# A change to a kernel

A Trainium2 kernel in raw Bass. Each change is traced through the code before it is run; then its result is given, and at the end why.

## The inputs

From the reference program:

~~~python
D_MODEL = 1024
BATCH = 1
SEQ = 512
DEPTH = 1
DEC_BATCH = 8
DEC_SEQ = 8
PAST_LEN = 512
PAGE_SIZE = 128
D_MIX = D_MODEL
C_POOL = D_MIX // 2
POOL_WINDOWS = (2, 4, 8, 16)
POOL_GC = C_POOL // len(POOL_WINDOWS)
POOL_HIST = max(POOL_WINDOWS) - 1
D_ATT = D_MIX - C_POOL
HEAD_DIM = 64
N_HEADS = D_ATT // HEAD_DIM
IDX_HEADS = 8
IDX_DIM = 64
TOPK_MAX = 256
N_BUCKETS = 32
MAX_DISTANCE = 128
D_FF = 4 * D_MODEL
Q_BLOCK = 128
EPS = 1e-6
OFF_Q = C_POOL
OFF_K = OFF_Q + D_ATT
OFF_V = OFF_K + D_ATT
OFF_QI = OFF_V + D_ATT
OFF_KI = OFF_QI + IDX_HEADS * IDX_DIM
OFF_WI = OFF_KI + IDX_DIM
D_IN = OFF_WI + IDX_HEADS
kernel_name = "hybrid_pool_dsa_decoder_step"
_drawn_inputs = setup_inputs
def setup_inputs(seed: int = 0) -> dict:
    key = jax.random.key(seed)
    ks = jax.random.split(key, 24)
    f32 = jnp.float32
    n_pages = PAST_LEN // PAGE_SIZE
    n_phys = (DEC_BATCH * n_pages * 5) // 4
    nrm = lambda k, shape, s: jax.random.normal(k, shape, f32) * s
    page_table = jax.random.permutation(ks[0], n_phys)[:DEC_BATCH * n_pages]
    page_table = page_table.reshape(DEC_BATCH, n_pages).astype(jnp.int32)
    return {
        "x_prompt": nrm(ks[1], (BATCH, SEQ, D_MODEL), 1.0),
        "x_sample": nrm(ks[2], (DEC_BATCH, DEC_SEQ, D_MODEL), 1.0),
        "cache_k": nrm(ks[3], (DEPTH, n_phys, PAGE_SIZE, N_HEADS, HEAD_DIM), 1.0),
        "cache_v": nrm(ks[4], (DEPTH, n_phys, PAGE_SIZE, N_HEADS, HEAD_DIM), 1.0),
        "cache_kidx": nrm(ks[5], (DEPTH, n_phys, PAGE_SIZE, IDX_DIM), 1.0),
        "state_pool": nrm(ks[6], (DEPTH, DEC_BATCH, POOL_HIST, C_POOL), 1.0),
        "page_table": page_table,
        "c_prompt": nrm(ks[7], (BATCH, D_MODEL), 1.0),
        "c_sample": nrm(ks[8], (DEC_BATCH, D_MODEL), 1.0),
        "rel_bias": nrm(ks[9], (N_BUCKETS, N_HEADS), 0.5),
        "ada_w": nrm(ks[10], (DEPTH, D_MODEL, 6 * D_MODEL), 0.3 * D_MODEL ** -0.5),
        "ada_b": nrm(ks[11], (DEPTH, 6 * D_MODEL), 0.02),
        "ln1_pre": 1.0 + nrm(ks[12], (DEPTH, D_MODEL), 0.05),
        "ln1_post": 1.0 + nrm(ks[13], (DEPTH, D_MODEL), 0.05),
        "ln2_pre": 1.0 + nrm(ks[14], (DEPTH, D_MODEL), 0.05),
        "ln2_post": 1.0 + nrm(ks[15], (DEPTH, D_MODEL), 0.05),
        "w_in": nrm(ks[16], (DEPTH, D_MODEL, D_IN), D_MODEL ** -0.5),
        "pool_w": nrm(ks[17], (DEPTH, len(POOL_WINDOWS), POOL_GC, POOL_GC), POOL_GC ** -0.5),
        "pool_scale": 1.0 + nrm(ks[18], (DEPTH, C_POOL), 0.1),
        "w_out": nrm(ks[19], (DEPTH, D_MIX, D_MODEL), D_MIX ** -0.5),
        "w_ff1": nrm(ks[20], (DEPTH, D_MODEL, D_FF), D_MODEL ** -0.5),
        "w_ff2": nrm(ks[21], (DEPTH, D_FF, D_MODEL), D_FF ** -0.5),
    }
def setup_inputs(seed=0):
    import zlib
    import numpy as np
    out = dict(_drawn_inputs(seed))
    spreads = {}
    factors = {'ln1_post': 3.843, 'ln2_pre': 3.854, 'ln2_post': 4.048}
    for name, (base, spread) in spreads.items():
        noise = np.random.default_rng([zlib.crc32(name.encode()), seed]).standard_normal(out[name].shape)
        drawn = base * np.exp(spread * noise) if base else spread * noise
        out[name] = __import__('jax').numpy.asarray(drawn.astype(out[name].dtype))
    for name, factor in factors.items():
        out[name] = (out[name] * factor).astype(out[name].dtype)
    return out
~~~

## The kernel

This version passes the check below. Parts that the changes do not touch are left out, as marked.

~~~python
from contextlib import ExitStack
import numpy as np
import concourse.bass as bass
from concourse import mybir
F32 = mybir.dt.float32
F32R = mybir.dt.float32r
I32 = mybir.dt.int32
ALU = mybir.AluOpType
ACT = mybir.ActivationFunctionType
AX_X = mybir.AxisListType.X
D = 1024
KC = D // 128
TP = 512
NT = TP // 128
# ... lines 15 to 18 left out
H, HD = 8, 64
# ... lines 20 to 49 left out
def constants():
# ... lines 51 to 60 left out
    for bp in range(4):
# ... lines 62 to 68 left out
        sel_p[32 * j, :] = 1.0
        for b in range(DB):
            sel_s[32 * j + 1 + b, b * DS:(b + 1) * DS] = 1.0
    sel_p[9, :] = sel_s[9, :] = 1.0
    parts["sel_t"], parts["sel_p"], parts["sel_s"] = sel_t, sel_p, sel_s
    parts["fold"] = np.concatenate([np.eye(TS), np.eye(TS)])
    heads = np.zeros((128, 64)); step = np.zeros((128, 64))
    for h in range(H):
        heads[h, h * DS:(h + 1) * DS] = 1.0
        for t in range(DS):
            step[h * DS + t, t::DS] = step[64 + h * DS + t, t::DS] = 1.0
    parts["heads"], parts["step"] = heads, step
    inv = np.zeros((128, 4, 16))
    for g, w in enumerate(WINDOWS):
        inv[:, g, :] = 1.0 / np.minimum(np.arange(16) + 1, w)
    parts["invcnt"] = inv.reshape(128, 64)
    new = np.zeros((128, 8))
    for b in range(DB):
        for t in range(DS):
            new[b * DS + t, t + 1:] = NEG
    parts["newmask"] = new
    at, spans = 0, {}
    for k, v in parts.items():
# ... lines 92 to 104 stand in the diff
    return p
PIECES = plan_pieces()
AT = {key: n for n, key in enumerate(PIECES)}
SPLIT = [n for n, key in enumerate(PIECES) if key[0] != "ada"]
NTH = {n: x for x, n in enumerate(SPLIT)}
POOL_LOW = (AT[("u", 0)], AT[("u", 1)])
DVE_LOW = {n: x for x, n in enumerate(n for n in SPLIT if n not in POOL_LOW)}
ADA_NTH = {key[1]: x for x, key in enumerate(key for key in PIECES if key[0] == "ada")}
COL0 = {"qi": OFF_QI, "k": OFF_K, "q": OFF_Q, "u": 0}
ADA_ROW = {i: (i if i < 8 else i - 12 if 12 <= i < 20 else i - 8 if i < 12 else i - 16) for i in range(24)}
def two_on(kind, i):
    return SPLIT[NTH[AT[(kind, i)]] + 2] + 1
def piece_shape(kind):
    if kind in ("ada", "v", "wo", "w2"):
        return 4, 512
    return {"kiwi": (KC, 136), "poolw": (NG, 128)}.get(kind, (KC, 256))
def plan_norms():
    squares = [(0, t) for t in range(NT + 1)] + [(1, t, 0) for t in range(NT + 1)]
    roots = [(0, t) for t in range(NT + 1)]
    for j in range(NT + 2):
        if j <= NT:
            squares.append((1, LATE[j], 1))
            roots.append((1, LATE[j]))
        if j:
            squares.append((2, LATE[j - 1]))
            roots.append((2, LATE[j - 1]))
    squares += [(3, t, 0) for t in range(NT + 1)] + [(3, t, 1) for t in LATE]
# ... lines 132 to 138 stand in the diff
    def take(key, bank):
        count[bank] += 1
        use[key] = (bank, count[bank])
    take("cT", 3)
    take("rowsT", 7)
    take(("ada", 1), 0), take(("ada", 5), 1), take(("ada", 3), 2), take(("ada", 7), 2)
    take(("modT", 0, 0), 3), take(("modT", 0, 1), 3)
    for kc in range(KC):
        take(("hT", 0, kc), 4 + (kc if kc < 4 else kc % 2))
    take(("hTS", 0), 3)
    for i in range(2):
        take(("qi", 2 * i), 6 * i), take(("qi", 2 * i + 1), 6 * i + 1), take(("qiR", i), 2), take(("qiS", i), 2)
    take("ki", 0), take("kw", 1), take("kiR", 2), take("kiS", 3), take("kiwi", 4)
    take("wiT", 4), take("wiR", 5)
    take("biasrow", 6)
    for t in range(1, NT):
        for h in range(H):
            take(("ix", t, h), (3 if h // 2 % 2 == 0 else 6) + h % 2)
    for bp in range(4):
        take(("kxT", bp), 5)
# ... lines 159 to 165 stand in the diff
        take(("uo", g), 3 + g % 2)
    for t in range(NT + 1):
        take(("kout", t), 5 + t % 3)
    for t in range(NT + 1):
        take(("v", t), 3 + t)
    for g in range(NG):
        take(("pm", g), g % 2), take(("pmS", g), 2)
    for n in range(NT * H + 4):
        if n < NT * H:
            take(("lg", n), 3 + n % 2)
        if n >= 5 and n % 2 == 1:
# ... lines 177 to 184 stand in the diff
        for c in range(4):
            take(("KT", b, c), (4 * b + c) % 3)
    for bp in range(4):
        take(("lgS", bp), 3), take(("lgSn", bp), 4)
        take(("pTS", bp), 5), take(("pTSn", bp), 6)
        take(("pvR", bp), 7), take(("pvS", bp), 6)
    take(("gP", 0, 0), 0), take(("gP", 0, 1), 1), take(("gS", 0), 2)
    for nh in range(2):
        for t in range(NT + 1):
            take(("wo", nh, t), LATE_BANK[t] if nh else 3 + t)
    take(("hTS", 1), 3)
    for kc in range(KC):
        take(("hT", 1, kc), 4 - kc % 2)
    take(("gP", 1, 0), 5), take(("gP", 1, 1), 6), take(("gS", 1), 7)
    for f in range(QF):
        for i in range(4):
            for u in range(4):
                take(("w1", 8 * f + 2 * i + u // 2, u % 2), (4 * i + u) % 3)
        for nh in range(2):
            for t in range(NT + 1):
                take(("w2", f, nh, t), LATE_BANK[t] if nh and f == QF - 1 else 3 + t)
    return use
USE = plan_banks()
def raw_slot(n):
    return EARLY_SLOT[n] if n < len(EARLY_SLOT) else n % NRAW
def last_use(kind, i):
# ... lines 211 to 214 left out
    return {"ada": ("ada", i), "kiwi": "kiR", "v": ("v", NT - 1), "poolw": ("pmS", NG - 1)}.get(kind) or {
        "wo": ("wo", i // 2, NT), "w2": ("w2", i // 4, i % 4 // 2, NT)}[kind]
def build_program(nc, a, o, spans):
    ctx = ExitStack()
    with ctx:
# ... lines 220 to 340 left out
        S = Signals()
# ... lines 342 to 380 left out
        ada = a["ada_w"][0].rearrange("(c p) n -> p c n", p=128)
# ... lines 382 to 390 left out
        N_AT = NT * H
# ... lines 392 to 399 left out
        def turned_out(out, hh):
            first = out[64 * hh:64 * hh + 64, 16 * hh:16 * hh + DS]
            return bass.AP(tensor=first.tensor, offset=first.offset, ap=[list(first.ap[0]), [32, 4], [128 + DS, 2], [1, DS]])
# ... lines 403 to 410 left out
        def low_done(eng, n):
            if n in POOL_LOW:
                eng.wait_ge(S["pool_side_low"], POOL_LOW.index(n) + 1)
# ... lines 414 to 421 left out
        def ada_read(eng, i):
            if i % 2:
                full(eng, ("ada", i))
# ... lines 425 to 427 left out
        def _(sp):
            def load_piece(n):
                kind, i = PIECES[n]
                before = [m for m in range(n) if raw_slot(m) == raw_slot(n)]
                if before and PIECES[before[-1]][0] == "ada":
# ... lines 433 to 439 left out
                if kind == "ada":
                    x = 512 * (i // 2)
                    sp.dma_start(v, ada[:, half, x:x + 512]).then_inc(s, 16)
                elif kind == "v":
                    sp.dma_start(v, w_in[:, half, OFF_V:OFF_QI]).then_inc(s, 16)
                elif kind in COL0:
                    x = COL0[kind] + 256 * i
                    sp.dma_start(v, w_in[:, :, x:x + 256]).then_inc(s, 16)
                elif kind == "kiwi":
                    sp.dma_start(v[:, :, 0:64], w_in[:, :, OFF_KI:OFF_WI]).then_inc(s, 16)
                    sp.dma_start(v[:, :, 64:128], w_in[:, :, OFF_KI:OFF_WI]).then_inc(s, 16)
                    sp.dma_start(v[:, :, 128:136], w_in[:, :, OFF_WI:D_IN]).then_inc(s, 16)
                elif kind == "poolw":
                    sp.dma_start(v, a["pool_w"][0].rearrange("g p n -> p g n")).then_inc(s, 16)
                elif kind == "wo":
                    nh = i // 2
                    sp.dma_start(v, w_o[:, half, 512 * nh:512 * nh + 512]).then_inc(s, 16)
                elif kind == "w1":
                    sp.dma_start(v, w_1[:, :, 256 * i:256 * i + 256]).then_inc(s, 16)
                else:
                    f, nh, k = i // 4, i % 4 // 2, 4 * (i % 2)
                    sp.dma_start(v, w_2[:, 8 * f + k:8 * f + k + 4, 512 * nh:512 * nh + 512]).then_inc(s, 16)
            sp.dma_start(c_in[0:1, :], a["c_prompt"]).then_inc(S["c_in_landed"], 16)
            sp.dma_start(c_in[1:9, :], a["c_sample"]).then_inc(S["c_in_landed"], 16)
            sp.dma_start(cst[:], a["consts"]).then_inc(S["consts_in"], 16)
            sp.dma_start(x_in[:, 0:NT, :], xp).then_inc(S["x_landed"], 16)
            sp.dma_start(x_in[0:TS, NT, :], xs).then_inc(S["x_landed"], 16)
            for n in range(AT[("k", 0)]):
# ... lines 468 to 474 stand in the diff
            def load_page(b, g, cache, rooms, landed):
                x = b % len(rooms)
                sp.dma_start(rooms[x][:, g, :], cache[bass.ds(page[b * NPG + g], 1)].rearrange("o p n -> (o p) n"))\
                    .then_inc(landed[x], 16)
            def load_pages(b, cache, rooms, landed):
# ... lines 480 to 488 stand in the diff
            full(sp, ("lg", N_AT - 1))
            load_pages(2, ck, k_rooms, k_page_in)
            for b in range(2):
                load_pages(b, cv, v_rooms, v_page_in)
            load_piece(AT[("wo", 0)])
            full(sp, ("KT", 0, 3))
            load_pages(3, ck, k_rooms, k_page_in)
            load_pages(2, cv, v_rooms, v_page_in)
            for b in (4, 5, 6):
                full(sp, ("KT", b - 3, 3))
                load_pages(b, ck, k_rooms, k_page_in)
            full(sp, ("pv", N_AT // 2 - 1))
            load_pages(3, cv, v_rooms, v_page_in)
            full(sp, ("pvR", 0))
            for b in (4, 5):
                load_pages(b, cv, v_rooms, v_page_in)
            load_piece(AT[("wo", 1)])
            full(sp, ("KT", 4, 3))
            load_pages(7, ck, k_rooms, k_page_in)
            full(sp, ("pvR", 1))
            for b in (6, 7):
                load_pages(b, cv, v_rooms, v_page_in)
            for n in range(AT[("wo", 0)] + 2, len(PIECES)):
# ... lines 512 to 524 left out
        def _(pool):
# ... lines 526 to 611 left out
            evacuated(pool, ("ada", 11))
            pool.dma_start(mod_rows[9:10, 0:1024], a["ada_b"][:, 2048:3072]).then_inc(S["bias_in"], 16)
            evacuated(pool, ("ada", 23))
            pool.dma_start(mod_rows[9:10, 1024:2048], a["ada_b"][:, 5120:6144]).then_inc(S["bias_in"], 16)
            evacuated(pool, ("qS", 1))
            evacuated(pool, ("lg", N_AT - 2))
            evacuated(pool, ("lg", N_AT - 1))
# ... lines 619 to 642 left out
        def _(pe):
# ... lines 644 to 669 left out
            def modulation(i):
                n = AT[("ada", i)]
                pe.wait_ge(raw_landed[raw_slot(n)], landed_at[n])
                r = raw_piece(n).rearrange("p (c n) -> p c n", c=4)
                if i % 2 == 0:
                    mod_bank[0] = claim(("ada", i + 1))
                out = mod_bank[0]
                for k4 in range(4):
                    last = mm(out[32 * k4:32 * k4 + 32, :], c_pad[:, 4 * (i % 2) + k4, :], r[:, k4, :],
                              i % 2 == 0, i % 2 == 1)
                if i % 2:
                    done(last, ("ada", i))
                else:
                    last.then_inc(S["ada_half"], 1)
            def turned_quarter(out, g, first=0):
                evacuated(pe, ("ada", first + 2 * g + 1))
# ... lines 686 to 698 left out
            def keep_busy(bank, n):
                for _ in range(n):
                    mm(psum[bank][:, :], cc("ident"), cst[:, 0:512], True, True)
            keep_busy(5, 6)
            modulation(0)
            keep_busy(5, 1)
            modulation(1)
            pe.wait_ge(S["small_in"], 96)
            done(turn(claim("rowsT")[:, 0:52], rows_in[:, :], 52), "rowsT")
            keep_busy(5, 1)
            modulation(4)
            keep_busy(5, 1)
            modulation(5)
# ... lines 712 to 718 left out
            modulation(2)
# ... lines 720 to 755 left out
            def project(kind, i, between=lambda: None):
                hi, lo, both = piece(kind, i)
                for j in range(2):
                    k = (kind, 2 * i + j)
                    done(chunk_p(claim(k)[:, :], hi, lo, slice(128 * j, 128 * j + 128)), k)
                    if j == 0:
                        fold_pending()
                        between()
                done(rows_s(claim((kind + "R", i))[:, :], both), (kind + "R", i))
                pending.append((kind, i))
# ... lines 766 to 775 left out
            def index_queries():
                hi0, lo0, both0 = piece("qi", 0)
                outs0 = [claim(("qi", j)) for j in range(2)]
                for kc in range(4):
                    list(rows_chunk(outs0, hi0, lo0, kc))
                    if kc == 0:
                        modulation(3)
# ... lines 783 to 786 left out
                modulation(6)
                hi1, lo1, both1 = piece("qi", 1)
                outs1 = [claim(("qi", 2 + j)) for j in range(2)]
                for kc in range(4):
                    list(rows_chunk(outs1, hi1, lo1, kc))
                    if kc == 0:
                        modulation(7)
# ... lines 794 to 871 left out
                for g in range(NPG):
                    two = kidx_pages[:, 2 * NPG * bp + 2 * g:2 * NPG * bp + 2 * g + 2, :].rearrange("p b d -> p (b d)")
                    last = turn(out[:, 128 * g:128 * g + 128], two, 128)
                done(last, ("kxT", bp))
            def more_projections():
                yield from project_steps("k", 1)
                yield from project_steps("q", 0)
            beside = more_projections()
            turn_kidx(0)
            for bp in range(4):
                evacuated(pe, ("kxT", bp))
                x = 512 * (bp % 2)
                out = claim(("ixS", bp))
                for b2 in range(2):
                    r = slice(64 * b2, 64 * b2 + 64)
                    last = mm(out[r, :], qi_s[r, bp, :], kx_t[r, x:x + 512], True, True)
                done(last, ("ixS", bp))
                out = claim(("ixSn", bp))
                for b2 in range(2):
                    r, b = slice(64 * b2, 64 * b2 + 64), 2 * bp + b2
                    last = mm(out[r, 0:DS], qi_s[r, bp, :], ki_s[r, b * DS:(b + 1) * DS], True, True)
                done(last, ("ixSn", bp))
                steps(beside, 4)
# ... lines 895 to 900 stand in the diff
                evacuated(pe, ("ixS", bp))
                last1 = mm(sc[0:TS, :], wi_b[:, bp, :], rows[:, bp % 2, 0:PAST], bp == 0, bp == 3)
                last2 = mm(scn[0:TS, 0:DS], wi_b[:, bp, :], rows[:, bp % 2, PAST:LS], bp == 0, bp == 3)
                if bp == 3:
                    done(last1, "scS")
                    done(last2, "scSn")
                else:
                    last2.then_inc(S["relu_used"], 1)
            def by_token(kind, first, name, x_hi, x_lo, x_s, f=None, between=None):
                outs = []
                for half in range(2):
                    hi, lo, _ = piece(kind, first + half)
                    if f is not None:
                        pe.wait_ge(S["w1_done"], 8 * f + 4 * (half + 1))
                        pe.wait_ge(S["w1s_done"], 8 * f + 4 * (half + 1))
                    for t in LATE if kind == "v" and half else range(NT + 1):
                        if half == 0:
                            outs.append(claim(name + (t,)))
                        for k4 in range(4):
                            k = 4 * half + k4
                            if t < NT:
                                tok = slice(128 * t, 128 * t + 128)
                                mm(outs[t][:, :], x_hi[:, k, tok], hi[:, k4, :], k == 0, False)
# ... lines 924 to 933 left out
                            between(t)
                    if half == 0:
                        last.then_inc(S["half_done"], 1)
            def by_token_late(kind, first, name, x_hi, x_lo, x_s):
                outs = {}
                for tiles in ((NT, 0), (1,), (2,), (3,)):
                    for half in range(2):
                        hi, lo, _ = piece(kind, first + half)
                        for t in tiles:
                            if half == 0:
                                outs[t] = claim(name + (t,))
                            for k4 in range(4):
                                k = 4 * half + k4
                                if t < NT:
                                    tok = slice(128 * t, 128 * t + 128)
                                    mm(outs[t][:, :], x_hi[:, k, tok], hi[:, k4, :], k == 0, False)
                                    mm(outs[t][:, :], x_hi[:, k, tok], lo[:, k4, :], False, False)
                                    last = mm(outs[t][:, :], x_lo[:, k, tok], hi[:, k4, :], False, k == 7)
                                else:
                                    mm(outs[t][:, :], x_s[:, k, :], hi[:, k4, :], k == 0, False)
                                    last = mm(outs[t][:, :], x_s[:, k, :], lo[:, k4, :], False, k == 7)
                            if half == 1:
                                done(last, name + (t,))
# ... lines 957 to 964 stand in the diff
                last = turn(out[:, 120 * g:120 * g + 120], hist_in[:, 128 * g:128 * g + 128], 120)
            done(last, "hist")
            project("u", 1)
            def turn_keys():
                evacuated(pe, ("k", 3))
                evacuated(pe, ("kS", 1))
                pe.wait_ge(S["ident_ok"], 1)
                for t in range(NT + 1):
                    out = claim(("kout", t))
                    for c in range(4):
                        y = out[:, 128 * c:128 * c + 128]
                        if t < NT:
                            mm(y, k_hi[:, c, 128 * t:128 * t + 128], ident_r[:, :], True, False)
                            last = mm(y, k_lo[:, c, 128 * t:128 * t + 128], ident_r[:, :], False, True)
                        else:
                            last = turn(y[0:TS, :], k_s[:, c, :], 128)
                    done(last, ("kout", t))
            def turn_channels(g):
                out = claim(("uo", g))
                turn(out[:, 0:128], u_t[:, g, 16 + TP - 128:16 + TP], 128)
                done(turn(out[0:TS, 128:256], new_u[:, TS * g:TS * g + TS], 128), ("uo", g))
            def first_channels():
                evacuated(pe, ("u", 1))
                evacuated(pe, ("uS", 0))
# ... lines 989 to 995 stand in the diff
                turn_channels(g)
            turn_keys()
            def pool_maps(g):
                if g == NG:
                    return
                hi, lo, _ = piece("poolw", 0)
                pe.wait_ge(S["pool_lo"], g + 1)
                wh, wl = hi[:, g, :], lo[:, g, :]
                for key, cols in ((("pm", g), slice(0, TP)), (("pmS", g), slice(TP, TP + TS))):
                    out = claim(key)[:, 0:cols.stop - cols.start]
                    mm(out, wh, pt_hi[:, cols], True, False)
                    mm(out, wh, pt_lo[:, cols], False, False)
                    done(mm(out, wl, pt_hi[:, cols], False, True), key)
            by_token("v", 0, ("v",), act_hi, act_lo, act_s, between=pool_maps)
            evacuated(pe, ("q", 3))
            def turn_pages(b, blocks=range(4)):
                pe.wait_ge(k_page_in[b % 3], 16 * NPG * (b // 3 + 1))
                for c in blocks:
                    out = claim(("KT", b, c))
                    for g in range(NPG):
                        last = turn(out[:, 128 * g:128 * g + 128], k_rooms[b % 3][:, g, 128 * c:128 * c + 128], 128)
                    done(last, ("KT", b, c))
            for n in range(N_AT + 4):
                if n == N_AT + 3:
                    turn_pages(0, range(3))
                if n == 2:
                    evacuated(pe, ("pmS", NG - 1))
                    keep_busy(2, 2)
                if n < N_AT and n % 2 == 0:
                    t, c = n // H, n % H // 2
                    L = 128 * (t + 1)
                    two_heads([("lg", n), ("lg", n + 1)], q_hi, q_lo, lambda r, c: k_hi[r, c, 0:L],
                              lambda r, c: k_lo[r, c, 0:L], c, slice(128 * t, 128 * t + 128), L)
                if n >= 5 and n % 2 == 1:
                    p = (n - 5) // 2
                    t, c = 2 * p // H, 2 * p % H // 2
                    if p == 0:
                        evacuated(pe, ("v", NT - 1))
                    evacuated(pe, ("pT", 2 * p))
                    evacuated(pe, ("pT", 2 * p + 1))
                    out = claim(("pv", p))[:, 0:256].rearrange("p (x n) -> p x n", x=2)
                    v = slice(128 * c, 128 * c + 128)
                    for kb in range(t + 1):
                        ph, pl = pair_probs(turned_hi, p, kb), pair_probs(turned_lo, p, kb)
                        mm(out, qiv_hi[:, kb, v], ph, kb == 0, False)
                        mm(out, qiv_hi[:, kb, v], pl, False, False)
                        last = mm(out, qiv_lo[:, kb, v], ph, False, kb == t)
                    done(last, ("pv", p))
                if 2 <= n <= N_AT + 1:
                    m = n - 2
                    pe.wait_ge(S["probs_ok"], m + 1)
                    out = claim(("pT", m))
# ... lines 1048 to 1055 stand in the diff
            turn_pages(0, range(3, 4))
            turn_pages(1)
            pe.wait_ge(S["padded"], 16)
            pe.wait_ge(S["chosen"], NT)
            evacuated(pe, ("kS", 1))
            def sample_logits(bp):
                out, new = claim(("lgS", bp)), claim(("lgSn", bp))
                ex = expand[:, 128 * bp:128 * bp + 128]
                mm(out[:, :], ex, score_s[:, 0:PAST], True, False)
                mm(new[:, 0:DS], ex, score_s[:, PAST:LS], True, False)
                for b2 in range(2):
                    for c in range(4):
                        b = 2 * bp + b2
                        evacuated(pe, ("KT", b, c))
                        last1 = mm(out[32 * c:32 * c + 32, :], q_pad[:, c, b, :], k_t[:, b2, c, :], False, b2 == 1)
                for b2 in range(2):
                    for c in range(4):
                        b = 2 * bp + b2
                        last2 = mm(new[32 * c:32 * c + 32, 0:DS], q_pad[:, c, b, :], k_s[:, c, b * DS:(b + 1) * DS], False, b2 == 1)
                done(last1, ("lgS", bp))
                done(last2, ("lgSn", bp))
            def turn_sample_probs(bp):
                pe.wait_ge(S["prob_new"], bp + 1)
# ... lines 1079 to 1136 left out
            evacuated(pe, ("pv", N_AT // 2 - 1))
            evacuated(pe, ("pvS", 3))
            by_token("wo", 0, ("wo", 0), act_hi, act_lo, act_s)
            by_token_late("wo", 2, ("wo", 1), act_hi, act_lo, act_s)
# ... lines 1141 to 1177 left out
            keep_busy(2, 2)
# ... lines 1179 to 1196 left out
        def piece_used(eng, pk):
# ... lines 1198 to 1200 left out
            elif kind == "wo" and i % 2 == 0:
# ... lines 1202 to 1207 left out
        def _(act):
# ... lines 1209 to 1265 left out
            def modulation(i):
                out = full(act, ("ada", i))
                if i in (13, 9):
                    full(act, ("modT", 0, 1) if i == 13 else ("modT", 1, 3))
                x = 256 * (ADA_ROW[i] - 1)
                free(run(mod_rows[:, x:x + 512], out[:, :]), ("ada", i))
# ... lines 1272 to 1276 left out
            modulation(1)
            free(run(rows_t[:, :], full(act, "rowsT")[:, 0:52]), "rowsT")
            modulation(5)
            hi_until(AT[("qi", 0)] + 1)
            turned_hidden(0, range(4))
            modulation(3)
            hi_until(AT[("qi", 1)] + 1)
            modulation(7)
            turned_hidden(0, range(4, KC))
            def pair_rows(kind, i):
                free(run(halves, full(act, (kind + "R", i))[:, :]), (kind + "R", i))
                hi_until(two_on(kind, i))
# ... lines 1289 to 1349 left out
                    k_chunk(2, full(act, ("k", 2)))
                    k_tail(0, full(act, ("kS", 0)))
                if bp == 2:
                    k_chunk(3, full(act, ("k", 3)))
                    pair_rows("k", 1)
                if bp == 3:
                    q_chunk(0, full(act, ("q", 0)))
                    k_tail(1, full(act, ("kS", 1)))
            q_chunk(1, full(act, ("q", 1)))
            pair_rows("q", 0)
            q_tail(0, full(act, ("qS", 0)))
            staged = [0]
            def stage_copy(out, r):
                n = staged[0]
                if n >= 2:
                    act.wait_ge(stage_out[n % 2], 16 * (n // 2))
                staged[0] += 1
                return n, run(stage[0:r, n % 2, :], out)
            def store(n, r, dst):
                act.dma_start(dst, stage[0:r, n % 2, :]).then_inc(stage_out[n % 2], 16)
            def heads(x):
                return x.rearrange("p h d -> p (h d)")
            def u_chunk(g, out):
# ... lines 1373 to 1378 stand in the diff
                         out[:, 0:2 * TS].rearrange("p (a b t) -> p a b t", a=2, b=DB)), ("uS", i))
            def last_rows(g):
                out = full(act, ("uo", g))
                run(near[64:128, 0, 128 * g:128 * g + 128], out[64:128, 0:128])
                free(run(near[0:TS, 0, 128 * g:128 * g + 128], out[0:TS, 128:256]), ("uo", g))
            pair("u", 0, u_chunk, u_tail)
# ... lines 1385 to 1390 stand in the diff
            pair_rows("q", 1)
            for g in range(2, NG):
                last_rows(g)
            for t in range(NT + 1):
                r = rows_of(t)
                n, ins = stage_copy(full(act, ("kout", t))[0:r, :], r)
                free(ins, ("kout", t))
                evacuated(act, ("kout", t))
                store(n, r, heads(o["k_p"][0, 0, 128 * t:128 * t + 128]) if t < NT
                      else o["k_s"][0].rearrange("b t h d -> (b t) (h d)"))
            q_tail(1, full(act, ("qS", 1)))
            hi_until(AT[("v", 1)] + 1)
            for g in range(NG):
                act.wait_ge(S["pooled"], g + 1)
                src = u_t[:, g, :]
                if g >= 1:
                    full(act, ("pmS", g - 1))
                run(pt_hi[:, 0:TP], src[:, 16:16 + TP])
                run(pt_hi[:, TP:TP + TS].rearrange("p (b t) -> p b t", b=DB),
                    src[:, 16 + TP:].rearrange("p (b s) -> p b s", b=DB)[:, :, SEG - DS:]).then_inc(S["pool_hi"], 1)
                if g == 0:
                    hi_until(AT[("poolw", 0)] + 1)
                    act.wait_ge(S["half_done"], 1)
# ... lines 1414 to 1425 left out
            hi_until(AT[("v", 1)] + 3)
            run(soft[:, 0, 0:1], zero1[:, :], ACT.Exp)
            for n in range(N_AT + 5):
                if n >= 6 and n % 2 == 0:
                    out = full(act, ("pv", (n - 6) // 2))
                    for m in (n - 6, n - 5):
                        t, h = m // H, m % H
                        r = slice(64 * (h % 2), 64 * (h % 2) + 64)
                        run(act_hi[r, 4 + h // 2, 128 * t:128 * t + 128], head_output(out, m)).then_inc(S["o_hi"], 1)
                if n < N_AT:
                    L = 128 * (n // H + 1)
                    evacuated(act, ("lg", n))
                    run(probs[:, n % 3, 0:L], probs[:, n % 3, 0:L], ACT.Exp, bias=soft[:, n % 3, 1:2], scale=-1.0,
                        accum_out=soft[:, n % 3, 2:3]).then_inc(S["exps"], 1)
                if 2 <= n <= N_AT + 1:
                    m = n - 2
                    L = 128 * (m // H + 1)
                    out = full(act, ("pT", m))
                    if m == 0:
                        for k in (staged[0], staged[0] + 1):
                            act.wait_ge(stage_out[k % 2], 16 * (k // 2))
                    if m >= 3:
                        full(act, ("pv", (m - 3) // 2))
# ... lines 1449 to 1457 stand in the diff
                if b >= 2:
                    full(act, ("lgS", b // 2 - 1))
                free(run(k_t[:, b % 2, c, :], out[:, :]), ("KT", b, c))
            for b in range(2):
                keep_keys(b, 0), keep_keys(b, 2)
            def sample_exp(bp):
                evacuated(act, ("lgSn", bp))
                run(rows[:, bp % 2, 0:LS], rows[:, bp % 2, 0:LS], ACT.Exp, bias=soft[:, bp % 2, 1:2], scale=-1.0,
                    accum_out=soft[:, bp % 2, 2:3]).then_inc(S["exp_s"], 1)
            keep_keys(2, 0)
            sample_exp(0)
            keep_keys(2, 2)
            keep_keys(3, 0), keep_keys(3, 2)
            for bp in range(4):
                out = full(act, ("pTS", bp))
                if bp >= 1:
                    full(act, ("pvR", bp - 1))
                free(run(p_t[:, 0:4, :], out[:, :].rearrange("p (g n) -> p g n", g=NPG)), ("pTS", bp))
                free(run(p_t[64:128, 4, :], full(act, ("pTSn", bp))[0:64, 0:128]), ("pTSn", bp))
                if bp < 3:
                    sample_exp(bp + 1)
                if bp >= 1:
                    full(act, ("pvS", bp - 1))
# ... lines 1481 to 1487 left out
                if bp == 1:
                    hi_until(AT[("wo", 0)] + 1)
            def keep_tokens(kind, f, nh, copy, low, last_piece):
# ... lines 1491 to 1494 left out
                if low >= 1:
                    prev = ("wo", 0, NT) if low == 1 else ("wo", 1, NT) if low == 2 else ("w2", (low - 3) // 2, (low - 3) % 2, NT)
# ... lines 1497 to 1499 left out
            hi_until(AT[("wo", 0)] + 3)
            for t in range(NT):
                square((1, t, 0), full(act, ("wo", 0, t))[:, :], left_sum(1, t))
            keep_tokens("wo", (), 0, False, 0, AT[("wo", 1)])
            evacuated(act, ("wo", 0, NT))
            square((1, NT, 0), out_t[0:TS, NT, 0:512], left_sum(1, NT))
            for j in range(NT + 2):
                if j <= NT:
                    t = LATE[j]
                    if j == NT:
                        hi_until(AT[("wo", 2)] + 3)
                    out = full(act, ("wo", 1, t))
                    if t == NT:
                        run(half_s[:, :], out[TS:2 * TS, :]).then_inc(S["low_rows"], 1)
                        evacuated(act, ("wo", 1, NT))
# ... lines 1515 to 1524 left out
            hi_until(AT[("wo", 3)] + 3)
# ... lines 1526 to 1557 left out
        def _(dve):
            link = Chain(dve, dve_chain)
            split = [0]
            def lo_until(n):
                while split[0] < min(n, len(PIECES)):
                    if split[0] in DVE_LOW:
                        split_lo(dve, nc.vector, split[0]).then_inc(lo_ready, 1)
                    split[0] += 1
# ... lines 1566 to 1637 left out
            lo_until(AT[("qi", 0)] + 1)
            split_hidden(0, range(4))
            lo_until(AT[("qi", 1)] + 1)
            turned_half(1)
            split_hidden(0, range(4, KC))
            for i in range(2):
# ... lines 1644 to 1646 left out
                lo_until(two_on("qi", i))
            dve.wait_ge(S["proj_hi"], 5)
            free(minus(ki_lo[:, :], full(dve, "ki")[:, :], ki_hi[:, :]), "ki")
            lo_until(AT[("kiwi", 0)] + 3)
# ... lines 1651 to 1656 left out
            for b2 in range(2):
                r = slice(64 * b2, 64 * b2 + 64)
                w0 = wi_b[r, :, DS * b2:DS * b2 + DS]
                diag = bass.AP(tensor=w0.tensor, offset=w0.offset, ap=[list(w0.ap[0]), [64 + 2 * DS, 4], [1, DS]])
# ... lines 1661 to 1683 left out
                    dve.wait_ge(S["relu_added"], n + 1)
                link(nc.vector.tensor_tensor(score[t][:, L - 128:L], score[t][:, L - 128:L], cc("causal"), ALU.add))
            k_low(1)
            lo_until(AT[("k", 0)] + 3)
            def choose(buf, n_sel):
                r = buf.shape[0]
                for left in range(n_sel, 0, -8):
                    link(nc.vector.max(top8[0:r, :], buf))
                    if left < 8:
                        link(nc.vector.memset(top8[0:r, left:8], TAKEN))
                    link(nc.vector.match_replace(buf, top8[0:r, :], buf, TAKEN))
                    yield
                nc.vector.tensor_scalar(buf, buf, TAKEN, NEG, ALU.not_equal, ALU.mult).then_inc(S["chosen"], 1)
                yield
            def all_choices():
                for t in range(1, NT):
                    yield from choose(score[t][:, :], SEL_P)
                yield from choose(score_s[:, :], SEL_S)
            rounds = all_choices()
            def some_rounds(n):
                for _ in range(n):
                    next(rounds, None)
            some_rounds(9)
# ... lines 1707 to 1730 stand in the diff
            for g in range(NG):
                dve.wait_ge(S["pool_hi"], g + 1)
                src = u_t[:, g, :]
                minus(pt_lo[:, 0:TP], src[:, 16:16 + TP], pt_hi[:, 0:TP])
                minus(pt_lo[:, TP:TP + TS].rearrange("p (b t) -> p b t", b=DB),
                      src[:, 16 + TP:].rearrange("p (b s) -> p b s", b=DB)[:, :, SEG - DS:],
                      pt_hi[:, TP:TP + TS].rearrange("p (b t) -> p b t", b=DB)).then_inc(S["pool_lo"], 1)
                dve.wait_ge(S["v_staged"], g + 1)
                free(minus(qiv_lo[:, g, :], full(dve, ("v", g))[:, :], qiv_hi[:, g, :]), ("v", g))
                if g == 1:
                    dve.wait_ge(S["v_low_rows"], 1)
                    free(nc.vector.tensor_tensor(v_s, full(dve, ("v", NT))[0:TS, :], tmp_s[:, :], ALU.add), ("v", NT))
                sc = rows_t[:, 16 + g:17 + g]
                dve.wait_ge(S["mixed_hi"], 2 * g + 1)
                free(scaled_minus(act_lo[:, g, :], full(dve, ("pm", g))[:, :], sc, act_hi[:, g, :]), ("pm", g))
                dve.wait_ge(S["mixed_hi"], 2 * g + 2)
                free(scaled_minus(act_s[:, g, TS:2 * TS], full(dve, ("pmS", g))[:, 0:TS], sc, act_s[:, g, 0:TS]), ("pmS", g))
            for n in range(N_AT + 5):
                if n - 1 in MOD_AT:
                    g = MOD_AT.index(n - 1)
                    free(add_bias(1, g, ("modT", 1, g)), ("modT", 1, g))
                    evacuated(dve, ("modT", 1, g))
                    if g == 3:
                        scale_gains(1)
                if n < N_AT:
# ... lines 1756 to 1762 left out
                if 3 <= n <= N_AT + 2:
# ... lines 1764 to 1767 left out
                if 1 <= n <= N_AT:
# ... lines 1769 to 1783 left out
                if n < N_AT:
                    some_rounds(1)
            split[0] = AT[("wo", 0)]
# ... lines 1787 to 1823 left out
            for bp in range(4):
# ... lines 1825 to 1835 left out
                if bp == 1:
                    lo_until(AT[("wo", 0)] + 1)
# ... lines 1838 to 1858 left out
            def sum_rows(nh):
                s = slice(512 * nh, 512 * nh + 512)
                dve.wait_ge(S["low_rows"], nh + 1)
                free(nc.vector.tensor_tensor(out_t[0:TS, NT, s], full(dve, ("wo", nh, NT))[0:TS, :], half_s[:, :], ALU.add),
                     ("wo", nh, NT))
# ... lines 1864 to 1867 left out
            lo_until(AT[("wo", 0)] + 3)
            for t in range(NT):
                dve.wait_ge(S["squares"], SQUARE[1, t, 0] + 1)
                free(nc.vector.tensor_tensor(out_t[:, t, 0:512], full(dve, ("wo", 0, t))[:, :], gate_p[:, 0:512], ALU.mult),
                     ("wo", 0, t))
            sum_rows(0)
            lo_until(AT[("wo", 1)] + 3)
# ... lines 1875 to 1877 left out
            for j in range(NT + 2):
                if j <= NT:
# ... lines 1880 to 1883 left out
                    else:
# ... lines 1885 to 1887 left out
                        ins = nc.vector.tensor_tensor(out_t[:, t, 512:D], full(dve, ("wo", 1, t))[:, :], gate_p[:, 512:D], ALU.mult)
                        free(ins, ("wo", 1, t))
                        evacuated(dve, ("wo", 1, t))
# ... lines 1891 to 1898 left out
            lo_until(AT[("wo", 3)] + 3)
            for f in range(QF):
                for i in range(4):
# ... lines 1902 to 1915 left out
                    lo_until(AT[("w1", p)] + 3)
                    if p == 0:
                        gates(1)
                for nh in range(2):
                    s = slice(512 * nh, 512 * nh + 512)
                    lo_until(AT[("w2", 4 * f + 2 * nh)] + 3)
# ... lines 1922 to 1935 left out
                    lo_until(AT[("w2", 4 * f + 2 * nh + 1)] + 3)
# ... lines 1937 to 1957 left out
def kernel(**inputs):
# ... lines 1959 to 1962 left out
    given = {name: np.ascontiguousarray(value) for name, value in inputs.items()}
    given["consts"] = consts
    arrays, a, o = {}, {}, {}
    for name, value in given.items():
# ... lines 1967 to 1973 left out
~~~

## The check

Each version is built for the chip and then run in the instruction-level simulator with its race detector on. The run must end, and the outputs must be finite and agree with the reference within bounds. A version can fail by a data race, a semaphore race, a deadlock, NaN or inf, wrong values, a read of memory that it has not written, or a refusal by the build. The simulator fills memory that was never written with NaN and refuses most reads of bytes that still belong to an earlier tile.

## Change 1, to the kernel above

~~~diff
--- before.py
+++ after.py
@@ -92,13 +92,15 @@
         spans[k] = (at, at + v.shape[1])
         at += v.shape[1]
     return np.concatenate(list(parts.values()), axis=1).astype(np.float32), spans
-FILL = [*range(12, 20), *range(8, 12), *range(20, 24)]
+AHEAD = (12, 13, 14, 15)
+FILL_AT = {16: 2, 17: 4, 18: 6, 19: 8, 8: 12, 9: 14, 10: 18, 11: 20, 20: 22, 21: 24, 22: 28, 23: 30}
+FILL = {n: i for i, n in FILL_AT.items()}
 def plan_pieces():
     p = [("ada", 0), ("ada", 1), ("ada", 4), ("ada", 5), ("qi", 0)]
     p += [("ada", 2), ("ada", 3), ("qi", 1), ("ada", 6), ("ada", 7)]
     p += [("kiwi", 0), ("k", 0), ("k", 1), ("q", 0), ("u", 0)]
-    p += [("u", 1), ("q", 1), ("v", 0), ("v", 1), ("poolw", 0)]
-    p += [("ada", i) for i in FILL]
+    p += [("ada", 12), ("ada", 13), ("u", 1), ("q", 1), ("ada", 14), ("ada", 15), ("v", 0), ("v", 1), ("poolw", 0)]
+    p += [("ada", i) for i in FILL_AT]
     p += [("wo", i) for i in range(4)]
     for f in range(QF):
         p += [("w1", 4 * f + i) for i in range(4)] + [("w2", 4 * f + i) for i in range(4)]
@@ -132,7 +134,7 @@
     roots += [(3, t) for t in LATE]
     return {key: n for n, key in enumerate(squares)}, {key: n for n, key in enumerate(roots)}
 SQUARE, ROOT = plan_norms()
-MOD_AT = (7, 11, 15, 19)
+MOD_AT = (5, 7, 9, 11)
 LATE_BANK = (1, 2, 5, 6, 0)
 def plan_banks():
     use, count = {}, [0] * 8
@@ -159,7 +161,9 @@
         take(("ixS", bp), 6), take(("ixSn", bp), 7)
         if bp == 0:
             take("scS", 3), take("scSn", 4)
+    take(("ada", 13), 5)
     take("hist", 5)
+    take(("ada", 15), 6)
     for kind, i in (("k", 0), ("k", 1), ("q", 0), ("u", 0), ("u", 1), ("q", 1)):
         take((kind, 2 * i), 0), take((kind, 2 * i + 1), 1), take((kind + "R", i), 2), take((kind + "S", i), 2)
     for g in range(NG):
@@ -177,8 +181,8 @@
             take(("pv", (n - 5) // 2), 6 + n // 2 % 2)
         if 2 <= n <= NT * H + 1:
             take(("pT", n - 2), 5 if n % 2 else 2)
-        if n >= 2 and n % 4 == 0 and n <= NT * H:
-            take(("ada", FILL[n // 2 - 1]), n // 4 % 2)
+        if n in FILL and FILL[n] % 2 == 0:
+            take(("ada", FILL[n] + 1), list(FILL_AT).index(FILL[n]) // 2 % 2)
         if n in MOD_AT:
             take(("modT", 1, MOD_AT.index(n)), (MOD_AT.index(n) + 1) % 2)
     for b in range(DB):
@@ -468,7 +472,7 @@
                 load_piece(n)
             page = []
             sp.wait_ge(S["table_in"], 16)
-            for n in range(AT[("k", 0)], AT[("ada", 12)] + 2):
+            for n in range(AT[("k", 0)], AT[("ada", 16)] + 2):
                 load_piece(n)
                 for i in range(len(page), min(len(page) + 4, DB * NPG)):
                     page.append(sp.value_load(table[0:1, i:i + 1], min_val=0, max_val=ck.shape[0] - 1))
@@ -480,9 +484,9 @@
                 for g in range(NPG):
                     load_page(b, g, cache, rooms, landed)
             sp.wait_ge(S["pool_lo"], NG)
-            for n in range(AT[("ada", 12)] + 2, AT[("wo", 0)]):
+            for n in range(AT[("ada", 16)] + 2, AT[("wo", 0)]):
                 load_piece(n)
-                x = n - AT[("ada", 12)] - 2
+                x = n - AT[("ada", 16)] - 2
                 if x < 2 * NPG:
                     load_page(x // NPG, x % NPG, ck, k_rooms, k_page_in)
             full(sp, ("lg", N_AT - 2))
@@ -895,6 +899,8 @@
                 if bp < 3:
                     turn_kidx(bp + 1)
                 steps(beside, 4)
+                if bp == 3:
+                    modulation(12)
                 if bp == 0:
                     sc, scn = claim("scS"), claim("scSn")
                 evacuated(pe, ("ixSn", bp))
@@ -957,8 +963,8 @@
                         if half == 0 and tiles == (3,):
                             last.then_inc(S["half_done"], 1)
             evacuated(pe, ("kxT", 3))
-            keep_busy(5, 3)
-            project("u", 0)
+            keep_busy(2, 3)
+            project("u", 0, lambda: modulation(13))
             pe.wait_ge(S["hist_in"], 16)
             out = claim("hist")
             for g in range(NG):
@@ -989,7 +995,8 @@
                 for g in range(2):
                     turn_channels(g)
             first_channels()
-            project("q", 1)
+            modulation(14)
+            project("q", 1, lambda: modulation(15))
             evacuated(pe, ("u", 3))
             evacuated(pe, ("uS", 1))
             for g in range(2, NG):
@@ -1048,8 +1055,8 @@
                     for kb in range(m // H + 1):
                         last = turn(out[:, 128 * kb:128 * kb + 128], probs[:, m % 3, 128 * kb:128 * kb + 128], 128)
                     done(last, ("pT", m))
-                if 2 <= n <= N_AT and n % 2 == 0:
-                    modulation(FILL[n // 2 - 1])
+                if n in FILL:
+                    modulation(FILL[n])
                 if n in MOD_AT:
                     key = ("modT", 1, MOD_AT.index(n))
                     done(turned_quarter(claim(key), key[2], 12), key)
@@ -1373,6 +1380,8 @@
                 if g == 0:
                     act.wait_ge(S["u_zero"], 1)
                 free(run(u_t[:, g, 16:16 + TP], out[:, :]), ("u", g))
+                if g == 0:
+                    modulation(13)
             def u_tail(i, out):
                 run(new_u[:, 2 * TS * i:2 * TS * i + 2 * TS], out[:, 0:2 * TS])
                 free(run(u_t[:, 2 * i:2 * i + 2, 16 + TP:].rearrange("p a (b s) -> p a b s", b=DB)[:, :, :, SEG - DS:],
@@ -1385,6 +1394,7 @@
             free(run(hist_t, full(act, "hist")[:, 0:480].rearrange("p (g n) -> p g n", g=NG)), "hist")
             pair("u", 1, u_chunk, u_tail)
             q_chunk(2, full(act, ("q", 2)))
+            modulation(15)
             for g in range(2):
                 last_rows(g)
             q_chunk(3, full(act, ("q", 3)))
@@ -1449,9 +1459,8 @@
                     run(turned_hi[:, m % 3, 0:L], out[:, 0:L]).then_inc(S["pt_hi_ok"], 1)
                 if n == 0:
                     hi_until(AT[("poolw", 0)] + 3)
-                if 3 <= n <= N_AT + 1 and n % 2 == 1:
-                    if FILL[(n - 3) // 2] % 2:
-                        modulation(FILL[(n - 3) // 2])
+                if n - 1 in FILL and FILL[n - 1] % 2:
+                    modulation(FILL[n - 1])
             split[0] = AT[("wo", 0)]
             def keep_keys(b, c):
                 out = full(act, ("KT", b, c))
@@ -1707,24 +1716,24 @@
             k_low(2)
             some_rounds(9)
             k_low(3)
-            lo_until(AT[("k", 1)] + 3)
+            lo_until(two_on("k", 1))
             some_rounds(9)
             q_low(0)
             some_rounds(4)
             q_low(1)
             some_rounds(5)
-            lo_until(AT[("q", 0)] + 3)
+            lo_until(two_on("q", 0))
             free(nc.vector.tensor_copy(score_s[:, 0:PAST], full(dve, "scS")[0:TS, :]), "scS")
             free(nc.vector.tensor_tensor(score_s[:, PAST:LS], full(dve, "scSn")[0:TS, 0:DS], cc("newmask", TS), ALU.add), "scSn")
             evacuated(dve, "scS")
             evacuated(dve, "scSn")
             for i in range(2):
                 some_rounds(10)
-                lo_until(AT[("u", i)] + 3)
+                lo_until(two_on("u", i))
             for c in (2, 3):
                 some_rounds(1)
                 q_low(c)
-            lo_until(AT[("q", 1)] + 3)
+            lo_until(two_on("q", 1))
             lo_until(AT[("v", 1)] + 1)
             some_rounds(9)
             lo_until(AT[("poolw", 0)] + 1)
~~~

### Trace

1. The diff, hunk by hunk.
   - `FILL` becomes a dict from trip n to ada index, and `plan_pieces` moves ada 12 to 15 earlier.
   - `MOD_AT` becomes (5, 7, 9, 11).
   - `plan_banks` gives bank 5 to ada 13 and bank 6 to ada 15, and rebuilds the bank 0/1 takes.
   - The SP load bounds move from ada 12 to ada 16.
   - PE: `modulation(12)` at bp 3, `keep_busy(5, 3)` becomes `keep_busy(2, 3)`, 13 goes inside `project("u", 0)`, 14 goes before `project("q", 1)` and 15 inside it, and FILL is read by key.
   - ACT: `modulation(13)` in `u_chunk`, `modulation(15)` after `q_chunk(2, ...)`, and FILL is read by n - 1.
   - DVE: four `lo_until` bounds become `two_on`.

2. Piece numbers. Old: u0 is 14, u1 15, q1 16, v0 17, v1 18, poolw 19, the sixteen ada 20 to 35, wo0 36. New: ada 12 and 13 are 15 and 16, u1 17, q1 18, ada 14 and 15 are 19 and 20, v0 21, v1 22, poolw 23, ada 24 to 35, wo0 again 36. Is any ada index lost? Early ones are 0 to 7 and 12 to 15; FILL_AT holds 16 to 19, 8 to 11 and 20 to 23. All 24 are there.

3. SP loads. The first loop now runs n = 11 to 25, fifteen trips with up to four page values each, which covers 32. The second runs n = 26 to 35, so x = 0 to 9, and `x < 2 * NPG` still covers x = 0 to 7, all eight pages. The slot map and the release waits are in left-out lines, so the slot pairings cannot be numbered.

4. Split bounds. `two_on("k", 1)` gives u0 + 1 = 15, the same as 12 + 3. `two_on("q", 0)` gives u1 + 1 = 18, where AT + 3 would have stopped at 16, before u1. u0 gives 19, u1 gives 22, q1 gives 23. Each permits exactly the second next split piece, as the ACT side's `two_on` does. `lo_until(AT[("v", 1)] + 1)` is also 23. This matches.

5. ada order on PE: 12, 13, 14, 15, then 16 (n=2), 17 (4), 18 (6), 19 (8), 8 (12), 9 (14), 10 (18), 11 (20), 20 (22), 21 (24), 22 (28), 23 (30). Piece order is the same, so `ADA_NTH` and the `ada_half` count agree.

6. Banks 0 and 1 in the attention loop. Takes: n=2 ada 17 bank 0; n=5 modT 0 bank 1; n=6 ada 19 bank 1; n=7 modT 1 bank 0; n=9 modT 2 bank 1; n=11 modT 3 bank 0; n=12 ada 9 bank 0; n=18 ada 11 bank 1; n=22 bank 0; n=28 bank 1. PE claims in that order. Can the claim at n=6 hang, one trip after modT 0? DVE frees modT 0 at the top of its trip 6, `if n - 1 in MOD_AT`. PE at n=6 has before that waited for `probs_ok` 5. Nothing printed makes DVE's trip 5 wait for PE's ada 18. No cycle shows.

7. Quarters. Quarter 2 at n=9 needs ada 17, which ACT copies at n=5. Quarter 3 at n=11 needs ada 19, which PE finishes at n=8 and ACT copies at n=9. ACT at n=9 asks for pT 7, which PE turns at n=9. The lag closes.

8. Reuse of `mod_rows`. ada 13 goes to columns 0:512 after `full(act, ("modT", 0, 1))`, and 15, 17 and 19 follow it on ACT. ada 9 goes to 0:512 at ACT n=15 after `("modT", 1, 3)`, done by PE at n=11. Pool's bias DMAs still follow evacuation of 11 and 23. Sound.

9. Bank 5: kxT 0 to 3, ada 13, hist, then kout. `modulation(12)` claims at bp 3, after `evacuated(pe, ("kxT", bp))`. The group stays open until `modulation(13)` in `project("u", 0, ...)`. Between them the old `keep_busy(5, 3)` would have overwritten the open sum, which explains the move to bank 2. ACT frees ada 13 inside `u_chunk`, before it takes hist. Bank 6: ixS 3, then ada 15, then kout 1; PE claims in that order too.

10. What does bank 2 hold at `keep_busy(2, 3)`? The helper is `mm(psum[bank][:, :], cc("ident"), cst[:, 0:512], True, True)`. It makes no claim and waits for nothing, and it writes all 128 partitions of the whole 2 KiB bank. `plan_banks` puts every `(kind + "R", i)` and `(kind + "S", i)` of k, q and u in bank 2: `take((kind + "R", i), 2), take((kind + "S", i), 2)`.

11. Which of those is live then? `more_projections` runs k 1 and q 0 through `steps(beside, 4)`, within the bp loop. No drain of `beside` follows the loop, and `project("u", 0)` comes next, so qR 0 has been written into bank 2 by the end of bp 3. Its fold to qS 0 is left to `fold_pending()` after the first chunk of u 0, as in `project`. Should the unprinted step generator already fold it, bank 2 would hold qS 0 instead.

12. Who reads it, and when? ACT in the bp loop reaches only `q_chunk(0, ...)` and `k_tail(1, ...)` at bp 3. After the loop come `q_chunk(1, ...)`, then `pair_rows("q", 0)` with `free(run(halves, full(act, (kind + "R", i))[:, :]), ...)`, then `q_tail(0, full(act, ("qS", 0)))`.

13. Is PE held until that read? PE's waits after the q 0 steps are the landing of ada 12, the claim of bank 5 for ada 13, ixSn 3 and ixS 3, then `evacuated(pe, ("kxT", 3))`. That last one guards bank 5, the old target. The ixS evacuations belong to the bp trip, and ACT's `pair_rows("q", 0)` is issued after its loop. The landing of ada 12 depends on an unseen slot release, but piece 15 is needed in no printed way after the qR copy. The first PE wait tied to bank 2 is in `fold_pending()`, inside `project("u", 0)`, after `keep_busy`. The later `keep_busy(2, 2)` at n == 2, by contrast, is preceded by `evacuated(pe, ("pmS", NG - 1))`, bank 2's own previous user.

14. Effect: TensorE writes bank 2 while ScalarE may be reading or still has to read qR 0. The Trainium skill's PSUM page says that a TensorE write and a ScalarE read of one bank and quadrant at once collide, and that the hardware does not arbitrate. PE order does not protect ACT's read of the bank. Should the write come first, ACT would copy identity products in place of the q rows. No semaphore separates the two, so a race detector has an unordered pair.

15. Weighing. Bank orders, FILL indices, `two_on` bounds and `mod_rows` reuse close on printed lines. The unguarded `keep_busy(2, 3)` over qR 0 does not close. It is unordered on every schedule the printed waits allow. Wrong values would be a consequence, but the race itself is met first. The remaining doubt is the left-out step generator and slot waits. The forecast is a data race on PSUM bank 2, between PE's filler matmuls and ACT's copy of the q rows.

Verdict before the run: it fails with a data race (chance of passing: 13 in 100).

### Result

The version failed with a data race.

~~~text
PsumBankConflict: PSUM bank conflict (core 0): Activation READ(bank2) and the earlier PE WRITE(bank2) both use PSUM bank 2, partitions 0-31, and nothing orders them: the earlier instruction is PE instruction #589 and engine Activation is only synchronized with PE instructions through #580.
Prior Instruction I-2135 :  PE Matmult out=[dt.float32@bank2_set:[[512, 128], [1, 512]]] in=[dt.float32@cst_set:[[1137, 128], [1, 512]], dt.float32@cst_set:[[1137, 128], [1, 128]]] start_tensor_calc=True stop_tensor_calc=True tile_size=(128, 128) tile_position=(0, 0) 
Current Instruction I-6820 : ACT Activation wait:S[bank_full2]>=12 out=[dt.float32@stage_s_set:[[512, 128], [1, 512]]] in=[dt.float32@bank2_set:[[512, 128], [1, 512]], 0, 1, 0] func=ActivationFunctionType.Copy  update:S[bank_free2]++1
~~~

## Trying a fix

Steps 10 to 14 found it. `bank_full2` >= 12 belongs to ACT's read: the twelfth bank 2 take is `("qR", 0)`, copied by `pair_rows("q", 0)`. PE's #589 is a filler matmul of `keep_busy(2, 3)`; ACT is ordered only through #580. The filler needs a bank whose last reader PE has awaited.

~~~diff
--- before.py
+++ after.py
@@ -964,5 +964,5 @@
                             last.then_inc(S["half_done"], 1)
             evacuated(pe, ("kxT", 3))
-            keep_busy(2, 3)
+            keep_busy(7, 3)
             project("u", 0, lambda: modulation(13))
             pe.wait_ge(S["hist_in"], 16)
~~~

Bank 7 last held `("ixSn", 3)`, and PE has passed `evacuated(pe, ("ixSn", bp))` at bp 3 before the filler. Its next printed user is `("kout", 2)`, claimed later on PE, whose first matmul starts a fresh group. The open sum of ada 12 stays alone in bank 5, and bank 2 keeps q rows intact. No wait or count changes. The risk left is a second fault in the moved pieces, such as a slot release in left-out lines. Chance of passing: 80 in 100.

The patched version passed the check.

The run confirms that bank 7 closes the race and that no second fault stops the check; the patched version was not run on a chip. The patch cures the fault with no wait added, and it gives up no overlap and no part of the change. Both `keep_busy(2, 2)` lines were left alone: the one at `n == 2` follows `evacuated(pe, ("pmS", NG - 1))`, while the lines before the last one are left out.

## Why change 1 failed

The deciding rule is that accesses by different engines to one PSUM bank and quadrant need an order; it comes from the Trainium skill's PSUM page and from the message. `keep_busy` calls neither `claim` nor any wait, so it relies on the wait in front of it. In the passing kernel `evacuated(pe, ("kxT", 3))` protected the filler, because both named bank 5.

A chip would be harmed (not run). A completed filler overwrites `qR` 0, and by that page an overlapping TensorE write and ScalarE read raises an error and returns wrong data.

The trace in hindsight. The forecast was right. Steps 10 to 13 decided it, naming the bank, the writer, the reader and the guard that covers the wrong bank.

Step 11 rested on the left-out step generator and left open whether bank 2 held `qR` 0 or `qS` 0; the count in the reader's wait settles that as `qR` 0. Step 13's placing of the first bank 2 wait inside `project("u", 0)` rests on the unprinted `fold_pending`. Step 3 left the slot pairings open; the patched version met no fault there.

To carry over. When a filler matmul that makes no claim is moved to another PSUM bank, list that bank's takes and find the wait on the issuing engine that proves its latest result was copied out; a wait that guarded the old bank need not carry over.
